# A change to a kernel

A Trainium2 kernel in raw Bass. Each change is traced through the code before it is run; then its result is given, and at the end why.

## The inputs

From the reference program:

~~~python
D_MODEL = 2048
BATCH = 1
SEQ = 256
DEPTH = 1
RMS_EPS = 1e-6
ATTN_HEADS = 16
ATTN_HEAD_DIM = 128
Q_LORA = 512
KV_LORA = 256
IDX_HEADS = 16
IDX_DIM = 64
INDEX_TOPK = 256
Q_BLOCK = 128
SSM_EXPAND = 2
SSM_INNER = SSM_EXPAND * D_MODEL
SSM_HEAD_DIM = 64
SSM_HEADS = SSM_INNER // SSM_HEAD_DIM
SSM_GROUPS = 8
SSM_HEADS_PER_GROUP = SSM_HEADS // SSM_GROUPS
SSM_STATE = 128
SSM_CONV = 4
SSM_CONV_DIM = SSM_INNER + 2 * SSM_GROUPS * SSM_STATE
SSM_CHUNK = 256
PEER_HEADS = 8
PEER_NKEYS = 128
PEER_EXPERTS = PEER_NKEYS * PEER_NKEYS
PEER_KEY_DIM = 128
PEER_TOPK = 16
PEER_BLOCK = 128
IN_WIDTHS = (Q_LORA, KV_LORA, IDX_DIM, IDX_HEADS, SSM_INNER, SSM_CONV_DIM, SSM_HEADS, D_MODEL, D_MODEL)
IN_WIDTH = sum(IN_WIDTHS)
IN_OFFSETS = tuple(int(o) for o in np.cumsum(IN_WIDTHS)[:-1])
kernel_name = "hybrid_dsa_mamba2_peer_block"
_drawn_inputs = setup_inputs
def setup_inputs(seed: int = 0) -> dict:
    key = jax.random.key(seed)
    ks = jax.random.split(key, 26)
    L = DEPTH
    f32 = jnp.float32
    def nrm(k, shape, fan_in):
        return jax.random.normal(k, shape, f32) * (fan_in ** -0.5)
    def gain(k, n):
        return 1.0 + 0.02 * jax.random.normal(k, (L, n), f32)
    dt0 = jnp.exp(jax.random.uniform(ks[13], (L, SSM_HEADS), f32, minval=float(np.log(1e-3)), maxval=float(np.log(1e-1))))
    return {
        "x": jax.random.normal(ks[0], (BATCH, SEQ, D_MODEL), f32),
        "g_norm1": gain(ks[1], D_MODEL),
        "w_in": nrm(ks[2], (L, D_MODEL, IN_WIDTH), D_MODEL),
        "g_cq": gain(ks[3], Q_LORA),
        "g_ckv": gain(ks[4], KV_LORA),
        "w_uq": nrm(ks[5], (L, Q_LORA, ATTN_HEADS * ATTN_HEAD_DIM), Q_LORA),
        "w_ukv": nrm(ks[6], (L, KV_LORA, ATTN_HEADS * 2 * ATTN_HEAD_DIM), KV_LORA),
        "g_qn": gain(ks[7], ATTN_HEAD_DIM),
        "g_kn": gain(ks[8], ATTN_HEAD_DIM),
        "w_iq": nrm(ks[9], (L, Q_LORA, IDX_HEADS * IDX_DIM), Q_LORA),
        "w_o_attn": nrm(ks[10], (L, ATTN_HEADS * ATTN_HEAD_DIM, D_MODEL), ATTN_HEADS * ATTN_HEAD_DIM),
        "conv_w": nrm(ks[11], (L, SSM_CONV, SSM_CONV_DIM), SSM_CONV),
        "conv_b": 0.02 * jax.random.normal(ks[12], (L, SSM_CONV_DIM), f32),
        "dt_bias": dt0 + jnp.log(-jnp.expm1(-dt0)),
        "a_log": jnp.log(jax.random.uniform(ks[14], (L, SSM_HEADS), f32, minval=1.0, maxval=16.0)),
        "d_skip": 1.0 + 0.1 * jax.random.normal(ks[15], (L, SSM_HEADS), f32),
        "g_ssm": gain(ks[16], SSM_INNER),
        "w_o_ssm": nrm(ks[17], (L, SSM_INNER, D_MODEL), SSM_INNER),
        "w_out": nrm(ks[18], (L, D_MODEL, D_MODEL), D_MODEL),
        "g_norm2": gain(ks[19], D_MODEL),
        "w_peer_q": nrm(ks[20], (L, D_MODEL, PEER_HEADS * 2 * PEER_KEY_DIM), D_MODEL),
        "peer_keys": nrm(ks[21], (L, PEER_HEADS, 2, PEER_NKEYS, PEER_KEY_DIM), PEER_KEY_DIM),
        "peer_u": nrm(ks[22], (L, PEER_EXPERTS, D_MODEL), D_MODEL),
        "peer_v": nrm(ks[23], (L, PEER_EXPERTS, D_MODEL), PEER_HEADS),
    }
def setup_inputs(seed=0):
    import zlib
    import numpy as np
    out = dict(_drawn_inputs(seed))
    spreads = {}
    factors = {'g_cq': 3.142,
     'g_ckv': 5.605,
     'g_qn': 6.281,
     'g_kn': 7.519,
     'g_ssm': 16.726,
     'conv_b': 3.958,
     'g_norm2': 7.468}
    for name, (base, spread) in spreads.items():
        noise = np.random.default_rng([zlib.crc32(name.encode()), seed]).standard_normal(out[name].shape)
        drawn = base * np.exp(spread * noise) if base else spread * noise
        out[name] = __import__('jax').numpy.asarray(drawn.astype(out[name].dtype))
    for name, factor in factors.items():
        out[name] = (out[name] * factor).astype(out[name].dtype)
    return out
~~~

## The kernel

This version passes the check below. Parts that the changes do not touch are left out, as marked.

~~~python
from contextlib import ExitStack
import concourse.bass as bass
from concourse import mybir
ALU = mybir.AluOpType
ACT = mybir.ActivationFunctionType
# ... lines 6 to 11 stand in the diff
BANK = 512
PIECE_KC = 2
RING = 4
AHEAD = RING - 1
# ... lines 16 to 21 stand in the diff
EPS = 1e-6
RSQRT_MAGIC = float(0x5F3759DF)
class Steps:
    def __init__(self, eng, sem):
        self.eng, self.sem, self.n, self.offset = eng, sem, 0, 0
    def mark(self, instruction):
        instruction.then_inc(self.sem, 1)
        self.n += 1
        return self.n
    def wait(self, n=None):
        self.eng.wait_ge(self.sem, self.offset + (self.n if n is None else n))
    def wait_apart(self, passed):
        self.wait()
        self.eng.sem_inc(passed, 1)
    def enter(self, index, per_trip, first=0):
        self.n -= first * per_trip
        self.start, self.per = self.n, per_trip
        self.offset, self.first = index * per_trip, first
# ... lines 40 to 42 left out
def hybrid_block(nc, x, g_norm1, w_in, g_cq, g_ckv, w_uq, w_ukv, g_qn, g_kn, w_iq, w_o_attn,
                 conv_w, conv_b, dt_bias, a_log, d_skip, g_ssm, w_o_ssm, w_out,
                 g_norm2, w_peer_q, peer_keys, peer_u, peer_v, out):
    T, D = x.shape[1], x.shape[2]
    NT = T // P
    KC = D // P
# ... lines 49 to 54 left out
    SH = dt_bias.shape[1]
    INNER = g_ssm.shape[1]
    SG = 8
    GH = SH // SG
    SHD = INNER // SH
# ... lines 60 to 62 left out
    TAPS = conv_w.shape[1]
    PH = peer_keys.shape[1]
    NK = peer_keys.shape[3]
    PK = 16
# ... lines 67 to 87 left out
    n_all = n_pq + 4 * KP
    assert all(n % RING == 0 for n in (n_idx, n_attn, J_P, n_ya, n_ssm, G_P, n_wout, n_pq, n_all))
    IN2 = KVL + IDXD + IDXH + SH
    def width_of(at):
        return BANK if at.per or at.k >= n_idx else (QL, IN2)[(at.k - n_first) // KP]
# ... lines 93 to 99 stand in the diff
        top[0] += (size + 31) // 32 * 32
# ... lines 101 to 115 stand in the diff
    rq_i = sb("rq_i", [P, 16], I32)
# ... lines 117 to 122 stand in the diff
    act_hi = sb("act_hi", [P, KC, T], F32R)
    act_lo = sb("act_lo", [P, KC, T], F32R)
    w_raw = sb("w_raw", [P, RING, PIECE_KC, BANK])
# ... lines 126 to 128 left out
    r_bc = top[0]
    bc_t = sb("bc_t", [P, 2 * SG, T])
    r_after_bc = top[0]
# ... lines 132 to 156 left out
    top[0] = r_qi
# ... lines 158 to 160 left out
    top[0] = r_attn_end
# ... lines 162 to 164 left out
    top[0] = r_after_bc
# ... lines 166 to 170 left out
    top[0] = r_attn_end
    ckvn = sb("ckvn", [P, NT, KVL])
    kidx2 = sb("kidx2", [P, NT, 2, IDXD])
    sp = sb("sp", [P, 8, NT * SH])
    x_junk2 = sb("x_junk2", [P, D])
    qi_lo = sb("qi_lo", [P, IDXH * IDXD // P, T], F32R)
    top[0] = r_after_bc
# ... lines 178 to 180 left out
    r_after_y = top[0]
# ... lines 182 to 195 left out
    UNITS = NT * PH
    top[0] = r_after_y
    x1 = sb("x1", [P, NT, D])
    r_keys = top[0]
    keys = sb("keys", [P, 2 * PH, P])
    top[0] = r_keys
    h2 = sb("h2", [P, NT, D])
    keys_t = sb("keys_t", [P, 2 * PH, NK])
    r_late = top[0]
    top[0] = r_bc
    gain2 = sb("gain2", [P, D])
    sq2 = sb("sq2", [P, NT, BANK])
    top[0] -= 4 * NT * BANK
    qp = sb("qp", [P, 2, 4, T])
# ... lines 210 to 215 stand in the diff
    top_f = sb("top_f", [P, 2, PK])
    cand = sb("cand", [P, PK, PK])
    pair_i = sb("pair_i", [P, PK], U32)
# ... lines 219 to 244 stand in the diff
        acc = [ctx.enter_context(nc.psum_tensor(f"acc{i}", [P, 2, BANK], F32)) for i in "AB"]
        A, B = acc
        small = ctx.enter_context(nc.psum_tensor("small", [P, 2, BANK], F32))
        pair_d = ctx.enter_context(nc.psum_tensor("pair_d", [P, 2, BANK], F32))
# ... lines 249 to 251 left out
        w_used = sem("w_used")
        acc_free_act = sem("acc_free_act")
        acc_free_dve = sem("acc_free_dve")
        small_full = sem("small_full")
# ... lines 256 to 302 left out
        h2_ready = sem("h2_ready")
        unit_ids = sem("unit_ids")
        top_ready = sem("top_ready")
        gate_exp = sem("gate_exp")
        u_landed = [sem(f"u_landed{i}") for i in range(U_RING)]
        v_landed = [sem(f"v_landed{i}") for i in range(V_RING)]
        u_free = sem("u_free")
        v_free = sem("v_free")
        v_ids = sem("v_ids")
# ... lines 312 to 318 stand in the diff
        U_first = 9
        U_idx = U_first + 4
# ... lines 321 to 326 left out
        G_U, G_ACT, G_DVE = 12, 10, 2
        sf_act_g, sf_dve_g = sf_act_j + J * J_ACT, sf_dve_j + J * J_DVE
        U_late = U_ssm + SG * G_U
# ... lines 330 to 336 left out
        af_dve_l, af_act_l = af_dve_g + 5 * SG, af_act_g + 2 * SG
        N_CONSTS = 7
        CQ_AT = (4, 5)
        FIRST_TOP = KP
# ... lines 341 to 347 stand in the diff
                    + sum(m % RING == k % RING and m <= k for m in gates))
        class At:
# ... lines 350 to 372 left out
        def _(sp):
# ... lines 374 to 424 left out
                        piece(n + 3 * KP + 2 * d + k, 2 * d + k, w_o_ssm, g * BANK + k * PIECE_KC * P, d * BANK)
            for base, w in ((n_wout, w_out), (n_pq, w_peer_q)):
# ... lines 427 to 436 stand in the diff
            def select(t, pattern, base, channel, fill):
                steps.wait()
                return pool.affine_select(out=t, in_=t, pattern=pattern, compare_op=ALU.is_ge, fill=fill,
                                          base=base, channel_multiplier=channel)
            steps.mark(pool.memset(ident[:, :], 0.0))
            steps.mark(pool.memset(tri[:, :], 1.0))
            steps.mark(pool.memset(ones[:, :], 1.0))
# ... lines 444 to 450 stand in the diff
            steps.mark(select(tri[:, :], [[1, P]], 0, -1, 0.0))
            for t in range(NT):
                steps.mark(select(causal[:, t, :], [[-1, T]], t * P, 1, -FAR))
# ... lines 454 to 460 stand in the diff
                pool.tensor_copy(cum_rhs0[:, i, :], t[:, :]).then_inc(consts, 1)
            for i in range(2):
# ... lines 463 to 466 left out
            with pool.Fori(0, J) as j:
                pool.wait_ge(acc_free_dve, j * J_AD + af_dve_j)
                pool.tensor_copy(conv_g[:, :, :], taps[:, :, bass.ds(j * 4 + XC, 4)]).then_inc(conv_g_ready, 1)
# ... lines 470 to 473 left out
            steps.wait()
# ... lines 475 to 496 left out
            for d in range(4):
                cols = slice(d * BANK, (d + 1) * BANK)
                pool.wait_ge(acc_free_dve, af_dve_l - 4 + d + 1)
                steps.mark(pool.tensor_tensor(yb[:, :, cols], yb[:, :, cols], gate_b[:, :, cols], ALU.mult))
                steps.wait()
                pool.tensor_tensor(ya[:, :, cols], ya[:, :, cols], yb[:, :, cols], ALU.add).then_inc(mixed, 1)
            pool.wait_ge(small_free_dve, sf_dve_l)
            pool.wait_ge(acc_free_dve, af_dve_l)
            for t in range(NT):
                pool.dma_start(x1[:, t, :], x[0, t * P:(t + 1) * P, :]).then_inc(late_landed[0], 16)
            pool.dma_start(keys[:, :, :], peer_keys[0].rearrange("h c k d -> k (h c) d")).then_inc(late_landed[1], 16)
            pool.dma_start(gain2[:, :], g_norm2[0:1, :].broadcast_to([P, D])).then_inc(late_landed[2], 16)
            def gather_u(u, k):
                n = PK * u + k
                if n >= U_RING:
# ... lines 512 to 518 stand in the diff
                if n >= V_RING:
# ... lines 520 to 543 stand in the diff
                slot = at.k % RING
                act.wait_ge(raw_landed[slot], at.landed())
                if at.per or at.k >= RING:
                    act.wait_ge(w_used, at.count(1 - RING))
                w = width_of(at)
                act.activation(w_hi[:, slot, :, 0:w], w_raw[:, slot, :, 0:w], ACT.Copy).then_inc(hi_split, 1)
# ... lines 550 to 552 left out
            def full(u):
                act.wait_ge(small_full, u + 1)
            def turn_hi(u, bank, dst, gain, first):
                full(u)
                for i in range(2):
                    ins = act.activation(dst[:, first + i, :], small[:, bank, i * T:(i + 1) * T], ACT.Copy,
                                         scale=1.0 if gain is None else gain[:, first + i:first + i + 1])
# ... lines 560 to 750 left out
            for n in range(4 * KP):
# ... lines 752 to 755 left out
                if b == 1 and k < 2:
                    for r in (2 * k, 2 * k + 1):
                        full(U_late + 8 + r)
                        act.activation(keys_t[:, 4 * r:4 * r + 4, :].rearrange("p c k -> p (c k)"),
                                       small[:, r % 2, :], ACT.Copy).then_inc(small_free_act, 1)
                if b and k in X1_AT:
# ... lines 762 to 768 stand in the diff
                for g in range(4):
                    for i in range(4):
                        ins = act.activation(v_eid[i * GROUP:(i + 1) * GROUP, u, :, g],
                                             eid[g * GROUP:(g + 1) * GROUP, u, 4 * i:4 * i + 4], ACT.Copy)
                ins.then_inc(v_ids, 1)
            def query_scores(b):
                for t in range(NT):
                    full(U_late + 20 + NT * b + t)
                    act.activation(sc[t][:, 4 * b:4 * b + 4, :].rearrange("p c k -> p (c k)"),
                                   small[:, t, :], ACT.Copy, scale=rstd[:, t:t + 1]).then_inc(small_free_act, 1)
            for n in range(4 * KP):
# ... lines 780 to 789 left out
                if k == KP - 1:
                    done(act, At(n_pq + n))
                    act.activation(qp[:, b % 2].rearrange("p c t -> p (c t)"),
                                   (A if b % 2 == 0 else B)[:, :, :].rearrange("p b n -> p (b n)"),
                                   ACT.Copy).then_inc(acc_free_act, 1)
            query_scores(3)
# ... lines 796 to 807 stand in the diff
            def split(at):
                slot = at.k % RING
# ... lines 810 to 816 left out
            def step(instruction):
                steps.mark(instruction)
                steps.wait()
# ... lines 820 to 1088 left out
            for n in range(4 * KP):
# ... lines 1090 to 1095 left out
                if k == KP - 1:
# ... lines 1097 to 1100 left out
                    dve.tensor_tensor(x1[:, :, cols], x1[:, :, cols], (A, B)[b % 2][:, :, :],
                                      ALU.add).then_inc(acc_free_dve, 1)
            def top_experts(u, between):
                t, h = u // PH, u % PH
                def wait():
                    steps.wait_apart(dve_passed)
                flat = cand[:, :, :].rearrange("p i j -> p (i j)")
                def best16(vals, idxs, tables):
                    for k in range(2):
                        e = slice(8 * k, 8 * k + 8)
                        for v, tb in zip(vals, tables):
                            steps.mark(dve.max(v[:, e], tb))
                        wait()
                        for v, ix, tb in zip(vals, idxs, tables):
                            steps.mark(dve.max_index(ix[:, e], v[:, e], tb))
                            if k == 0:
# ... lines 1117 to 1124 stand in the diff
                steps.mark(dve.tensor_copy(top_f[:, :, :], top_i[:, :, :]))
# ... lines 1126 to 1133 stand in the diff
                steps.wait()
                step(dve.tensor_copy(pair_f[:, :, :], pair_hl[:, :, :]))
# ... lines 1136 to 1165 stand in the diff
                for g in range(4):
                    tokens = slice(g * GROUP, (g + 1) * GROUP)
                    for i in range(4):
# ... lines 1169 to 1182 stand in the diff
                    ticked[0] += 1
            ticked = [0]
# ... lines 1185 to 1208 left out
            dotted = [4]
# ... lines 1210 to 1216 left out
            dotted = [12]
            def two_more():
                some_dots(0, dotted[0], 2)
                dotted[0] += 2
# ... lines 1221 to 1241 stand in the diff
                slot = at.k % RING
                pe.wait_ge(lo_split, at.count(1))
# ... lines 1244 to 1266 left out
            def transpose_to(out, in_, n=P):
                return pe.transpose(out, in_, ident[0:n, 0:n])
# ... lines 1269 to 1514 left out
            for n in range(4 * KP):
# ... lines 1516 to 1523 left out
                if k == 0 and b >= 2:
                    pe.wait_ge(acc_free_act, af_act_l + b - 1)
                piece(At(n_pq + n), BANK, (A, B)[b % 2], q_act_hi, q_act_lo, PIECE_KC * k, k == 0, k == KP - 1, True)
                if n < 2:
                    turn_x1(6 + n)
                if k == SCORES_AT and b:
# ... lines 1530 to 1539 stand in the diff
                    for c in range(4):
                        ps = ((A, B), (small, pair_d))[t][c // 2]
# ... lines 1542 to 1549 stand in the diff
_OUTS = [((1, 256, 2048), "float32")]
def kernel(**inputs):
    import numpy as _np
# ... lines 1553 to 1557 left out
    for name in _INS:
        a = _np.ascontiguousarray(inputs[name])
        arrays[f"in_{name}_dram"] = a
        args.append(nc.dram_tensor(f"in_{name}_dram", a.shape, _mybir.dt.from_np(a.dtype), kind="ExternalInput").ap())
    for i, (shape, dtype) in enumerate(_OUTS):
        dt = _mybir.dt.from_np(_np.dtype(dtype))
        args.append(nc.dram_tensor(f"out_{i}_dram", shape, dt, kind="ExternalOutput").ap())
# ... lines 1565 to 1568 left out
~~~

## The check

Each version is built for the chip and then run in the instruction-level simulator with its race detector on. The run must end, and the outputs must be finite and agree with the reference within bounds. A version can fail by a data race, a semaphore race, a deadlock, NaN or inf, wrong values, a read of memory that it has not written, or a refusal by the build. The simulator fills memory that was never written with NaN and refuses most reads of bytes that still belong to an earlier tile. The race detector takes semaphore waits and drains, with what follows from them, as order. Queue order serves between TensorE's matmuls and transposes, except in the row-tile case below; on another engine it does not order a compute instruction's write after an earlier compute instruction's read, whatever the distance. It also counts as data races, when nothing orders them, two engines on one PSUM bank and 32-partition quadrant, reads included; two matmuls from different row tiles of one tiling mode into one bank and quadrant; and two Pool instructions in which different Q7 cores both read or both write the same 16 partitions, the cores being counted from each operand's start partition. A wait on an engine's compute instruction covers its earlier compute instructions. Most reads of SBUF or PSUM bytes last written under another tensor's name are refused, padding included.

## Change 1, to the kernel above

~~~diff
--- before.py
+++ after.py
@@ -6,6 +6,7 @@
 AX = mybir.AxisListType
 F32 = mybir.dt.float32
 F32R = mybir.dt.float32r
+U8 = mybir.dt.uint8
 I32 = mybir.dt.int32
 U32 = mybir.dt.uint32
 P = 128
@@ -16,6 +17,8 @@
 U_RING = 4
 V_RING = 8
 GROUP = 32
+DENSE = 32
+LOT = 16
 NEG = -1.0e30
 FAR = 3.0e38
 TAKEN = -3.4e38
@@ -93,7 +96,7 @@
     top = [(nc.sbuf_base + 63) // 64 * 64]
     most = [0]
     def sb(name, shape, dtype=F32):
-        size = 4
+        size = 1 if dtype == U8 else 4
         for s in shape[1:]:
             size *= s
         t = nc.alloc_sbuf_tensor_at(name, shape, dtype, offset=top[0])
@@ -101,15 +104,17 @@
         most[0] = max(most[0], top[0])
         return t
     ident = sb("ident", [P, P])
+    r_ident_end = top[0]
     ident_r = sb("ident_r", [P, P], F32R)
     cum_rhs0 = sb("cum_rhs0", [P, 3, P], F32R)
     cum_rhs1 = sb("cum_rhs1", [P, 2, P], F32R)
     future_r = sb("future_r", [P, P], F32R)
     tri = sb("tri", [P, P])
     ones = sb("ones", [P, P])
-    iota16 = sb("iota16", [P, PK])
-    iota_i = sb("iota_i", [P, PK], I32)
+    r_consts = top[0]
+    iota = sb("iota", [P, P])
     COLS = 5 * CC + KC + XC + (QL + KVL) // P + 2 + KC
+    r_columns = top[0]
     columns = sb("columns", [P, COLS])
     steps_bc = sb("steps_bc", [P, 3, SH])
     rq_v = sb("rq_v", [P, 16])
@@ -117,6 +122,8 @@
     rq_a = sb("rq_a", [P, 16])
     ss = sb("ss", [P, 16])
     rstd = sb("rstd", [P, 16])
+    iota_i = sb("iota_i", [P, P], I32)
+    top[0] -= 4 * P
     per_head = sb("per_head", [P, 5, SH])
     da_split = sb("da_split", [P, 4, SH], F32R)
     r_act = top[0]
@@ -210,6 +217,7 @@
     top[0] = r_after_bc
     q_act_hi = sb("q_act_hi", [P, KC, T], F32R)
     q_act_lo = sb("q_act_lo", [P, KC, T], F32R)
+    r_sc_first = top[0]
     sc_first = sb("sc_first", [P, 2 * PH, NK])
     top_v = sb("top_v", [P, 2, PK])
     top_i = sb("top_i", [P, 2, PK], U32)
@@ -219,26 +227,57 @@
     pair_hl = sb("pair_hl", [P, 2, PK], U32)
     pair_f = sb("pair_f", [P, 2, PK])
     pick = sb("pick", [P, PK, PK])
-    part = sb("part", [P, 2, PK])
-    pair_v = sb("pair_v", [P, UNITS, PK])
+    pair_v = sb("pair_v", [P, 8, PK])
     g_max = sb("g_max", [P, UNITS])
     g_sum = sb("g_sum", [P, UNITS])
     g_inv = sb("g_inv", [P, 1])
+    first = sb("first", [P, UNITS, PK])
     eid = sb("eid", [P, UNITS, PK], U32)
+    v_eid = sb("v_eid", [P, UNITS, PK // 4, 4], U32)
     gate = sb("gate", [P, UNITS, PK])
-    dots = sb("dots", [P, UNITS, PK])
-    gelu = sb("gelu", [P, UNITS, PK])
-    assert top[0] <= r_after_y
+    dots = sb("dots", [P, 2, PK])
+    gelu = sb("gelu", [P, 2, PK])
+    share = sb("share", [P, 2, PK])
+    assert top[0] <= r_after_y, top[0] - r_after_y
     top[0] = r_late
+    r_sc_last = top[0]
     sc = [sc_first, sb("sc_last", [P, 2 * PH, NK])]
-    v_eid = sb("v_eid", [P, UNITS, PK // 4, 4], U32)
+    second = sb("second", [P, UNITS, PK])
     weight = sb("weight", [P, 2, PK // 4, 4, GROUP])
-    share = sb("share", [P, UNITS, PK])
+    top[0] = r_ident_end
+    one_first = sb("one_first", [P, 2, LOT, DENSE])
+    assert top[0] <= r_consts
+    top[0] = r_columns
+    picks_t = sb("picks_t", [P, 3, T])
+    gm = sb("gm", [P, UNITS, PK])
+    assert top[0] <= r_act
     top[0] = r_act
     u_slots = sb("u_slots", [P, U_RING, D])
     v_slots = sb("v_slots", [P, V_RING, D])
     assert U_RING * D * 4 <= 2 * KC * T * 4
-    assert top[0] <= r_after_bc and most[0] <= nc.sbuf_usable_end, most[0]
+    assert top[0] <= r_after_bc
+    top[0] = r_after_bc
+    h2_t = sb("h2_t", [P, KC, T])
+    ud = sb("ud", [P, 2, D])
+    top[0] = r_keys + 4 * NT * D
+    ut = sb("ut", [P, 2, 4, P])
+    junk = [None, sb("junk1", [P, 2, D], U8)]
+    top[0] = r_bc
+    junk[0] = sb("junk0", [P, 2, D], U8)
+    dense = []
+    for i, at_byte in enumerate((r_after_y, r_keys + 4 * D, r_sc_first, r_sc_last)):
+        top[0] = at_byte
+        dense.append(sb(f"dense{i}", [P, DENSE // 4, T]))
+    top[0] = r_after_bc + 4 * KC * T
+    h2_late = sb("h2_late", [P, D])
+    vd, one_second = [], []
+    for i, at_byte in enumerate((r_after_bc + 4 * D, r_after_bc, r_after_bc + 12 * D, r_after_y + 4 * D)):
+        top[0] = at_byte
+        vd.append(sb(f"vd{i}", [P, D]))
+    for i, at_byte in enumerate((r_after_bc + 12 * D, r_after_bc)):
+        top[0] = at_byte
+        one_second.append(sb(f"one_second{i}", [P, LOT, P]))
+    assert most[0] <= nc.sbuf_usable_end, most[0]
     with ExitStack() as ctx:
         def sem(name):
             return ctx.enter_context(nc.semaphore(name))
@@ -312,7 +351,28 @@
         shared = sem("shared")
         gelued = sem("gelued")
         weighed = sem("weighed")
-        merged = sem("merged")
+        h_full = sem("h_full")
+        h_turned = sem("h_turned")
+        x1_pushed = sem("x1_pushed")
+        ud_landed = [sem(f"ud_landed{i}") for i in range(2)]
+        ut_full = sem("ut_full")
+        ut_done = sem("ut_done")
+        ut_used = sem("ut_used")
+        d_taken = sem("d_taken")
+        hb_full = sem("hb_full")
+        hb_turned = sem("hb_turned")
+        normed = sem("normed")
+        picks_full = sem("picks_full")
+        picks_turned = sem("picks_turned")
+        squares = sem("squares")
+        second_ready = sem("second_ready")
+        first_ready = sem("first_ready")
+        g_full = sem("g_full")
+        g_taken = sem("g_taken")
+        vd_landed = [sem(f"vd_landed{i}") for i in range(4)]
+        vd_free = sem("vd_free")
+        merged_act = sem("merged_act")
+        merged_dve = sem("merged_dve")
         stored = sem("stored")
         U_turn_x = 1
         S0_dve = 1 + 8
@@ -341,7 +401,21 @@
         TOP_TICKS = 3
         X1_AT = (4, 5)
         SCORES_AT = 0
-        LEAD = 2
+        LEAD = PK + 4
+        FIRST_DENSE = NK - DENSE
+        LAST_GATHERED = FIRST_DENSE * NK - 1
+        QUARTERS = 4 * DENSE
+        EARLY_QUARTERS = 28
+        DENSE_UNITS = 5
+        LOTS = T // LOT
+        def top_units(u):
+            return (range(3), range(3, 7), range(7, 11), range(11, 14), range(14, 16))[u] if u < 5 else range(0)
+        def quarters_before(u, q):
+            n = QUARTERS - EARLY_QUARTERS
+            i = 4 * u + q
+            return n * (i + 1) // (4 * DENSE_UNITS) - n * i // (4 * DENSE_UNITS)
+        def halves_before(i):
+            return 2 * DENSE * min(i + 1, 29) // 29 - 2 * DENSE * min(i, 29) // 29
         def gate_loads(trips, k):
             gates = range(2 * KP, 3 * KP)
             return (trips * sum(m % RING == k % RING for m in gates)
@@ -427,10 +501,31 @@
                 with sp.Fori(0, 2) as d:
                     for k in range(2):
                         full_block(d * (2 * KP) + (base + k * KP), k * KP, w, d * (2 * BANK) + k * BANK)
-            for t in range(NT):
-                sp.wait_ge(merged, 2 * (t + 1))
-                sp.dma_start(out[0, t * P:(t + 1) * P, :], x1[:, t, :]).then_inc(stored, 16)
-            sp.wait_ge(stored, 16 * NT)
+            sp.wait_ge(w_used, n_all)
+            for b in range(DENSE):
+                if b >= 2:
+                    sp.wait_ge(ut_full, 4 * (b - 1))
+                sp.dma_start(ud[:, b % 2, :], peer_u[0, (FIRST_DENSE + b) * NK:(FIRST_DENSE + b + 1) * NK, :]
+                             ).then_inc(ud_landed[b % 2], 16)
+            for b in range(DENSE):
+                if b == 0:
+                    sp.wait_ge(hb_full, 4)
+                elif b == 1:
+                    sp.wait_ge(g_full, LOTS)
+                elif b == 3:
+                    sp.wait_ge(x1_pushed, NT)
+                elif b >= 4:
+                    sp.wait_ge(vd_free, b - 3)
+                sp.dma_start(vd[b % 4][:, :], peer_v[0, (FIRST_DENSE + b) * NK:(FIRST_DENSE + b + 1) * NK, :]
+                             ).then_inc(vd_landed[b % 4], 16)
+            sp.wait_ge(merged_act, 4)
+            sp.dma_start(out[0, 0:P, :], h2[:, 0, :]).then_inc(stored, 16)
+            for i in range(2):
+                cols = slice(i * 2 * BANK, (i + 1) * 2 * BANK)
+                sp.wait_ge(merged_act, 4 + i + 1)
+                sp.wait_ge(merged_dve, i + 1)
+                sp.dma_start(out[0, P:2 * P, cols], u_slots[:, 0, cols]).then_inc(stored, 16)
+            sp.wait_ge(stored, 16 * 3)
         @block.gpsimd
         def _(pool):
             steps = Steps(pool, pool_step)
@@ -444,7 +539,7 @@
             steps.mark(pool.memset(causal[:, :, :], FAR))
             steps.mark(pool.memset(keep_c[:, :], 0.0))
             steps.mark(pool.memset(keep[:, 0:P], 0.0))
-            steps.mark(pool.iota(iota_i[:, :], pattern=[[1, PK]], base=0, channel_multiplier=0))
+            steps.mark(pool.iota(iota_i[:, :], pattern=[[1, P]], base=0, channel_multiplier=0))
             steps.wait()
             steps.mark(pool.affine_select(out=ident[:, :], in_=ident[:, :], compare_op=ALU.not_equal, fill=1.0,
                                           base=0, pattern=[[-1, P]], channel_multiplier=1))
@@ -454,7 +549,7 @@
             steps.mark(select(keep_c[:, 0:P], [[-1, P]], 0, 1, NEG))
             steps.mark(select(keep_c[:, P:3 * P], [[-1, T]], P, 1, NEG))
             steps.mark(select(keep[:, 0:P], [[1, P]], 0, -1, NEG))
-            steps.mark(pool.tensor_copy(iota16[:, :], iota_i[:, :]))
+            steps.mark(pool.tensor_copy(iota[:, :], iota_i[:, :]))
             steps.wait()
             pool.tensor_copy(ident_r[:, :], ident[:, :]).then_inc(consts, 1)
             for i, t in enumerate((tri, ones, ones)):
@@ -512,7 +607,8 @@
                     pool.wait_ge(u_free, n - U_RING + 1)
                     pool.sem_inc(pool_passed, 1)
                 pool.indirect_dma_start(u_slots[:, n % U_RING, :], None, peer_u[0],
-                                        bass.IndirectOffsetOnAxis(ap=eid[:, u, k:k + 1], axis=0)
+                                        bass.IndirectOffsetOnAxis(ap=eid[:, u, k:k + 1], axis=0),
+                                        bounds_check=LAST_GATHERED if n >= U_RING else NK * NK - 1, oob_is_err=False
                                         ).then_inc(u_landed[n % U_RING], 16)
             def gather_v(u, m):
                 n = PK * u + m
@@ -520,24 +616,25 @@
                     pool.wait_ge(v_free, (n - V_RING) // 4 + 1)
                     pool.sem_inc(pool_passed, 1)
                 pool.indirect_dma_start(v_slots[:, n % V_RING, :], None, peer_v[0],
-                                        bass.IndirectOffsetOnAxis(ap=v_eid[:, u, m // 4, m % 4:m % 4 + 1], axis=0)
+                                        bass.IndirectOffsetOnAxis(ap=v_eid[:, u, m // 4, m % 4:m % 4 + 1], axis=0),
+                                        bounds_check=LAST_GATHERED if n >= V_RING else NK * NK - 1, oob_is_err=False
                                         ).then_inc(v_landed[n % V_RING], 16)
             pool.wait_ge(w_used, n_pq)
-            for u in range(LEAD):
-                pool.wait_ge(unit_ids, u + 1)
-                for k in range(PK):
-                    gather_u(u, k)
+            def next_u(n):
+                if n % PK == 0:
+                    pool.wait_ge(unit_ids, n // PK + 1)
+                gather_u(n // PK, n % PK)
+            for n in range(LEAD):
+                next_u(n)
             pool.wait_ge(w_used, n_all)
             pool.wait_ge(h2_ready, NT)
             pool.wait_ge(small_full, U_late + 20 + 4 * NT)
-            for u in range(UNITS):
-                if u + LEAD < UNITS:
-                    pool.wait_ge(unit_ids, u + LEAD + 1)
-                pool.wait_ge(v_ids, u + 1)
-                for k in range(PK):
-                    if u + LEAD < UNITS:
-                        gather_u(u + LEAD, k)
-                    gather_v(u, k)
+            for n in range(PK * UNITS):
+                if n + LEAD < PK * UNITS:
+                    next_u(n + LEAD)
+                if n % PK == 0:
+                    pool.wait_ge(v_ids, n // PK + 1)
+                gather_v(n // PK, n % PK)
         @block.scalar
         def _(act):
             def split(at):
@@ -762,7 +859,7 @@
                     x1_turn(2 * (b - 1) + X1_AT.index(k))
             def unit_softmax(u):
                 act.wait_ge(top_ready, u + 1)
-                act.activation(gate[:, u, :], pair_v[:, u, :], ACT.Exp, bias=g_max[:, u:u + 1],
+                act.activation(gate[:, u, :], pair_v[:, u % 8, :], ACT.Exp, bias=g_max[:, u:u + 1],
                                accum_out=g_sum[:, u:u + 1]).then_inc(gate_exp, 1)
             def spread_ids(u):
                 act.wait_ge(unit_ids, u + 1)
@@ -796,12 +893,85 @@
             spread_ids(0)
             unit_softmax(1)
             spread_ids(1)
-            for u in range(UNITS):
-                if u + LEAD < UNITS:
-                    unit_softmax(u + LEAD)
-                    spread_ids(u + LEAD)
+            for r in range(8):
+                act.wait_ge(h_full, r + 1)
+                act.activation(h2_t[:, 4 * (r % 4):4 * (r % 4) + 4, r // 4 * P:(r // 4 + 1) * P],
+                               small[:, r % 2, :].rearrange("p (c t) -> p c t", c=4), ACT.Copy).then_inc(h_turned, 1)
+            def take_quarter(i):
+                act.wait_ge(ut_full, i + 1)
+                if i >= 2:
+                    act.wait_ge(ut_used, i - 1)
+                act.activation(ut[:, i % 2, :, :].rearrange("p c e -> p (c e)"), small[:, i % 2, :],
+                               ACT.Copy).then_inc(ut_done, 1)
+            def take_block(b):
+                act.wait_ge(ut_used, 4 * (b + 1))
+                if b == 0:
+                    act.wait_ge(x1_pushed, 1)
+                if b == 2 * (DENSE // 4):
+                    act.wait_ge(unit_ids, PH)
+                if b == 3 * (DENSE // 4):
+                    act.wait_ge(unit_ids, UNITS)
+                act.activation(dense[b // (DENSE // 4)][:, b % (DENSE // 4), :],
+                               pair_d[:, b % 2, 0:T], ACT.Gelu).then_inc(d_taken, 1)
+            taken = [0]
+            def take_quarters(n):
+                for i in range(taken[0], taken[0] + n):
+                    if i + 1 < QUARTERS:
+                        take_quarter(i + 1)
+                    if i % 4 == 3:
+                        take_block(i // 4)
+                taken[0] += n
+            def unit_gelu(u):
                 act.wait_ge(u_free, PK * (u + 1))
-                act.activation(gelu[:, u, :], dots[:, u, :], ACT.Gelu).then_inc(gelued, 1)
+                act.activation(gelu[:, u % 2, :], dots[:, u % 2, :], ACT.Gelu).then_inc(gelued, 1)
+                for v in top_units(u):
+                    if v >= 2:
+                        unit_softmax(v)
+                        spread_ids(v)
+            def second_keys(j):
+                if j >= 2:
+                    act.wait_ge(g_full, j - 1)
+                for i in range(LOT):
+                    ins = act.activation(one_second[j % 2][:, i, :], iota[:, :], ACT.Square,
+                                         bias=picks_t[:, 2, j * LOT + i:j * LOT + i + 1])
+                ins.then_inc(squares, 1)
+                act.wait_ge(squares, j + 1)
+                act.activation(one_second[j % 2][:, :, :], one_second[j % 2][:, :, :], ACT.Relu, scale=-1.0,
+                               bias=iota[:, 1:2]).then_inc(second_ready, 1)
+            take_quarter(0)
+            take_quarters(EARLY_QUARTERS)
+            unit_gelu(0)
+            for u in range(PH):
+                if u == DENSE_UNITS:
+                    for r in range(4):
+                        act.wait_ge(hb_full, r + 1)
+                        act.activation(h2_late[:, r * BANK:(r + 1) * BANK], pair_d[:, r % 2, :],
+                                       ACT.Copy).then_inc(hb_turned, 1)
+                    for t in range(NT):
+                        act.wait_ge(picks_full, t + 1)
+                        act.activation(picks_t[:, 0:2, t * P:(t + 1) * P],
+                                       pair_d[:, t, 0:2 * P].rearrange("p (c t) -> p c t", c=2), ACT.Copy)
+                        act.activation(picks_t[:, 2, t * P:(t + 1) * P], pair_d[:, t, 2 * P:3 * P], ACT.Copy,
+                                       scale=-1.0).then_inc(picks_turned, 1)
+                    act.wait_ge(picks_turned, NT)
+                for q in range(4):
+                    if u < DENSE_UNITS:
+                        take_quarters(quarters_before(u, q))
+                    elif u < DENSE_UNITS + 2:
+                        for j in range(2):
+                            second_keys(8 * (u - DENSE_UNITS) + 2 * q + j)
+                    if q == 3:
+                        unit_gelu(u + 1)
+            for u in range(PH + 1, UNITS):
+                unit_gelu(u)
+            act.wait_ge(vd_free, DENSE)
+            for c in range(4):
+                act.activation(h2[:, 0, c * BANK:(c + 1) * BANK], (A, B)[c // 2][:, c % 2, :],
+                               ACT.Copy).then_inc(merged_act, 1)
+            act.wait_ge(v_free, 4 * UNITS)
+            for c in (0, 2):
+                act.activation(u_slots[:, 0, c * BANK:(c + 1) * BANK], (small, pair_d)[c // 2][:, 0, :],
+                               ACT.Copy).then_inc(merged_act, 1)
         @block.vector
         def _(dve):
             steps = Steps(dve, dve_step)
@@ -1117,8 +1287,6 @@
                                 steps.mark(dve.match_replace(tb, v[:, e], tb, TAKEN))
                         wait()
                 dve.wait_ge(small_free_act, sf_act_l + 4 + NT * (h // 2) + t + 1)
-                steps.mark(dve.tensor_copy(part[:, 0, :], iota16[:, :]))
-                wait()
                 best16([top_v[:, c, :] for c in range(2)], [top_i[:, c, :] for c in range(2)],
                        [sc[t][:, 2 * h + c, :] for c in range(2)])
                 between()
@@ -1126,8 +1294,8 @@
                 steps.mark(dve.tensor_tensor(cand[:, :, :], top_v[:, 0, :].unsqueeze(2).broadcast_to([P, PK, PK]),
                                              top_v[:, 1, :].unsqueeze(1).broadcast_to([P, PK, PK]), ALU.add))
                 wait()
-                best16([pair_v[:, u, :]], [pair_i], [flat])
-                dve.tensor_scalar(g_max[:, u:u + 1], pair_v[:, u, 0:1], -1.0, None, ALU.mult).then_inc(top_ready, 1)
+                best16([pair_v[:, u % 8, :]], [pair_i], [flat])
+                dve.tensor_scalar(g_max[:, u:u + 1], pair_v[:, u % 8, 0:1], -1.0, None, ALU.mult).then_inc(top_ready, 1)
                 between()
                 steps.mark(dve.tensor_scalar(pair_hl[:, 0, :], pair_i[:, :], 4, None, ALU.logical_shift_right))
                 steps.mark(dve.tensor_scalar(pair_hl[:, 1, :], pair_i[:, :], PK - 1, None, ALU.bitwise_and))
@@ -1136,30 +1304,41 @@
                 picks = (pick, cand)
                 for c in range(2):
                     steps.mark(dve.tensor_tensor(picks[c][:, :, :], pair_f[:, c, :].unsqueeze(2).broadcast_to([P, PK, PK]),
-                                                 iota16[:, :].unsqueeze(1).broadcast_to([P, PK, PK]), ALU.is_equal))
+                                                 iota[:, 0:PK].unsqueeze(1).broadcast_to([P, PK, PK]), ALU.is_equal))
                 steps.wait()
                 for c in range(2):
                     steps.mark(dve.tensor_tensor(picks[c][:, :, :], picks[c][:, :, :],
                                                  top_f[:, c, :].unsqueeze(1).broadcast_to([P, PK, PK]), ALU.mult))
                 steps.wait()
                 for c in range(2):
-                    steps.mark(dve.tensor_reduce(part[:, c, :], picks[c][:, :, :], AX.X, ALU.add))
+                    steps.mark(dve.tensor_reduce((first, second)[c][:, u, :], picks[c][:, :, :], AX.X, ALU.add))
                 steps.wait()
-                dve.scalar_tensor_tensor(eid[:, u, :], part[:, 0, :], float(NK), part[:, 1, :], ALU.mult,
+                dve.scalar_tensor_tensor(eid[:, u, :], first[:, u, :], float(NK), second[:, u, :], ALU.mult,
                                          ALU.add).then_inc(unit_ids, 1)
             def some_dots(u, first, n):
                 for k in range(first, first + n):
                     i = PK * u + k
                     dve.wait_ge(u_landed[i % U_RING], (i // U_RING + 1) * 16)
+                    if i >= 2:
+                        dve.wait_ge(u_free, i - 1)
+                    if i == PK:
+                        dve.wait_ge(small_full, U_late + 20 + 4 * NT)
+                    if i == PK * PH:
+                        dve.wait_ge(hb_turned, 4)
                     slot = u_slots[:, i % U_RING, :]
-                    dve.tensor_tensor_reduce(slot, slot, h2[:, u // PH, :], 1.0, 0.0, ALU.mult, ALU.add,
-                                             dots[:, u, k:k + 1]).then_inc(u_free, 1)
-            def weights_of(u):
+                    dve.tensor_tensor_reduce(junk[min(u, 1)][:, i % 2, :], slot,
+                                             h2[:, 0, :] if u < PH else h2_late[:, :], 1.0, 0.0, ALU.mult, ALU.add,
+                                             dots[:, u % 2, k:k + 1]).then_inc(u_free, 1)
+            def norm_gate(u):
                 dve.wait_ge(gate_exp, u + 1)
                 step(dve.reciprocal(g_inv[:, 0:1], g_sum[:, u:u + 1]))
+                step(dve.tensor_scalar(gate[:, u, :], gate[:, u, :], g_inv[:, 0:1], None, ALU.mult))
+                dve.scalar_tensor_tensor(gm[:, u, :], first[:, u, :], float(FIRST_DENSE), gate[:, u, :], ALU.is_lt,
+                                         ALU.mult).then_inc(normed, 1)
+            def weights_of(u):
+                dve.wait_ge(normed, u + 1)
                 dve.wait_ge(gelued, u + 1)
-                dve.scalar_tensor_tensor(share[:, u, :], gelu[:, u, :], g_inv[:, 0:1], gate[:, u, :], ALU.mult,
-                                         ALU.mult).then_inc(shared, 1)
+                dve.tensor_tensor(share[:, u % 2, :], gelu[:, u % 2, :], gm[:, u, :], ALU.mult).then_inc(shared, 1)
                 dve.wait_ge(shared, u + 1)
                 if u >= 2:
                     dve.wait_ge(v_free, 4 * (u - 1))
@@ -1169,14 +1348,25 @@
                         ins = dve.tensor_tensor(
                             weight[i * GROUP:(i + 1) * GROUP, u % 2, :, g, :],
                             ident[tokens, tokens].unsqueeze(1).broadcast_to([GROUP, 4, GROUP]),
-                            share[tokens, u, 4 * i:4 * i + 4].unsqueeze(2).broadcast_to([GROUP, 4, GROUP]), ALU.mult)
+                            share[tokens, u % 2, 4 * i:4 * i + 4].unsqueeze(2).broadcast_to([GROUP, 4, GROUP]), ALU.mult)
                 ins.then_inc(weighed, 1)
-            def merge(t):
-                dve.wait_ge(v_free, 4 * PH * (t + 1))
-                for i, ps in enumerate(((A, B), (small, pair_d))[t]):
-                    cols = x1[:, t, i * 2 * BANK:(i + 1) * 2 * BANK]
-                    dve.tensor_tensor(cols, cols, ps[:, :, :].rearrange("p b n -> p (b n)"),
-                                      ALU.add).then_inc(merged, 1)
+            def first_keys(j):
+                lot = slice(j * LOT, (j + 1) * LOT)
+                o = one_first[:, j % 2, :, :]
+                if j >= 2:
+                    dve.wait_ge(g_full, j - 1)
+                step(dve.tensor_tensor(o, iota[:, FIRST_DENSE:NK].unsqueeze(1).broadcast_to([P, LOT, DENSE]),
+                                       picks_t[:, 0, lot].unsqueeze(2).broadcast_to([P, LOT, DENSE]), ALU.is_equal))
+                dve.tensor_tensor(o, o, picks_t[:, 1, lot].unsqueeze(2).broadcast_to([P, LOT, DENSE]),
+                                  ALU.mult).then_inc(first_ready, 1)
+            def gate_lot(j):
+                dve.wait_ge(g_full, j + 1)
+                gates = small[:, j % 2, :].rearrange("p (t b) -> p b t", b=DENSE)
+                n = DENSE // 4
+                for i in range(4):
+                    o = dense[i][:, :, j * LOT:(j + 1) * LOT]
+                    ins = dve.tensor_tensor(o, o, gates[:, i * n:(i + 1) * n, :], ALU.mult)
+                ins.then_inc(g_taken, 1)
             def next_tick():
                 if ticked[0] < 4 * KP:
                     tick(At(n_pq + ticked[0]))
@@ -1221,21 +1411,39 @@
             top_experts(2, two_more)
             for u in range(1, UNITS):
                 some_dots(u, 0, 4)
+                for v in top_units(u - 1):
+                    norm_gate(v)
                 weights_of(u - 1)
                 dotted = [4]
-                def four_dots():
-                    some_dots(u, dotted[0], 4)
-                    dotted[0] += 4
-                if u + LEAD < UNITS:
-                    top_experts(u + LEAD, four_dots)
-                else:
-                    four_dots()
-                    four_dots()
-                some_dots(u, 12, 4)
-                if u == PH + LEAD:
-                    merge(0)
+                def dots_to(n):
+                    some_dots(u, dotted[0], n - dotted[0])
+                    dotted[0] = n
+                calls = 2 * len(top_units(u))
+                called = [0]
+                def between():
+                    called[0] += 1
+                    dots_to(4 + 12 * called[0] // calls)
+                for v in top_units(u):
+                    top_experts(v, between)
+                if u == DENSE_UNITS + 1:
+                    dve.wait_ge(picks_turned, NT)
+                    first_keys(0)
+                    first_keys(1)
+                if 0 <= u - DENSE_UNITS - 1 < 2:
+                    for i in range(8):
+                        j = 8 * (u - DENSE_UNITS - 1) + i
+                        dots_to(4 + 12 * (i + 1) // 8)
+                        if j == 0:
+                            dve.wait_ge(d_taken, DENSE)
+                        gate_lot(j)
+                        if j + 2 < LOTS:
+                            first_keys(j + 2)
+                dots_to(PK)
             weights_of(UNITS - 1)
-            merge(1)
+            dve.wait_ge(v_free, 4 * UNITS)
+            for c in (1, 3):
+                dve.tensor_copy(u_slots[:, 0, c * BANK:(c + 1) * BANK], (small, pair_d)[c // 2][:, 1, :]
+                                ).then_inc(merged_dve, 1)
         @block.tensor
         def _(pe):
             def piece(at, width, acc_out, hi, lo, kc, first, last, channels):
@@ -1530,10 +1738,100 @@
                     key_scores(b - 1)
             key_scores(3)
             pe.wait_ge(small_free_act, sf_act_l + 4 + 4 * NT)
+            pe.wait_ge(h2_ready, NT)
+            for r in range(8):
+                if r >= 2:
+                    pe.wait_ge(h_turned, r - 1)
+                for c in range(4):
+                    k = 4 * (r % 4) + c
+                    ins = transpose_to(small[:, r % 2, c * P:(c + 1) * P], h2[:, r // 4, k * P:(k + 1) * P])
+                ins.then_inc(h_full, 1)
+            def push_x1(t, banks):
+                for c in range(4):
+                    ins = pe.matmul(banks[c // 2][:, c % 2, :], ident[:, :], x1[:, t, c * BANK:(c + 1) * BANK],
+                                    start=True, stop=False)
+                ins.then_inc(x1_pushed, 1)
+            pe.wait_ge(acc_free_act, af_act_l + 4)
+            push_x1(0, (A, B))
+            pe.wait_ge(h_turned, 8)
+            def turn_quarter(i):
+                b, q = i // 4, i % 4
+                pe.wait_ge(ud_landed[b % 2], (b // 2 + 1) * 16)
+                if i >= 2:
+                    pe.wait_ge(ut_done, i - 1)
+                for c in range(4):
+                    k = 4 * q + c
+                    ins = transpose_to(small[:, i % 2, c * P:(c + 1) * P], ud[:, b % 2, k * P:(k + 1) * P])
+                ins.then_inc(ut_full, 1)
+            quartered = [0]
+            def dense_quarters(n):
+                for i in range(quartered[0], quartered[0] + n):
+                    b, q = i // 4, i % 4
+                    if i + 1 < QUARTERS:
+                        turn_quarter(i + 1)
+                    pe.wait_ge(ut_done, i + 1)
+                    if q == 0 and b >= 2:
+                        pe.wait_ge(d_taken, b - 1)
+                    for c in range(4):
+                        ins = pe.matmul(pair_d[:, b % 2, 0:T], ut[:, i % 2, c, :], h2_t[:, 4 * q + c, :],
+                                        start=q == 0 and c == 0, stop=q == 3 and c == 3)
+                    ins.then_inc(ut_used, 1)
+                quartered[0] += n
+            def turn_late():
+                pe.wait_ge(d_taken, DENSE)
+                for r in range(4):
+                    if r >= 2:
+                        pe.wait_ge(hb_turned, r - 1)
+                    for c in range(4):
+                        ins = transpose_to(pair_d[:, r % 2, c * P:(c + 1) * P], h2_t[:, 4 * r + c, P:2 * P])
+                    ins.then_inc(hb_full, 1)
+                pe.wait_ge(normed, UNITS)
+                for t in range(NT):
+                    pe.wait_ge(hb_turned, t + 3)
+                    for c, of in enumerate((first, gate, second)):
+                        ins = transpose_to(pair_d[:, t, c * P:(c + 1) * P],
+                                           of[:, t * PH:(t + 1) * PH, :].rearrange("p u k -> p (u k)"))
+                    ins.then_inc(picks_full, 1)
+            def scatter_gates(j):
+                pe.wait_ge(second_ready, j + 1)
+                pe.wait_ge(first_ready, j + 1)
+                if j >= 2:
+                    pe.wait_ge(g_taken, j - 1)
+                for i in range(LOT):
+                    ins = pe.matmul(small[:, j % 2, i * DENSE:(i + 1) * DENSE], one_second[j % 2][:, i, :],
+                                    one_first[:, j % 2, i, :], start=True, stop=True)
+                ins.then_inc(g_full, 1)
+            halved = [0]
+            def dense_halves(n):
+                for i in range(halved[0], halved[0] + n):
+                    b, t = i // 2, i % 2
+                    if t == 0:
+                        pe.wait_ge(vd_landed[b % 4], (b // 4 + 1) * 16)
+                    for c in range(4):
+                        ins = pe.matmul(((A, B), (small, pair_d))[t][c // 2][:, c % 2, :],
+                                        dense[b // (DENSE // 4)][:, b % (DENSE // 4), t * P:(t + 1) * P],
+                                        vd[b % 4][:, c * BANK:(c + 1) * BANK], start=False, stop=t == 0 and b == DENSE - 1)
+                    if t == 1:
+                        ins.then_inc(vd_free, 1)
+                halved[0] += n
+            turn_quarter(0)
+            dense_quarters(EARLY_QUARTERS)
             for u in range(UNITS):
                 t, h = u // PH, u % PH
-                pe.wait_ge(weighed, u + 1)
+                if u == DENSE_UNITS:
+                    turn_late()
+                if u == PH:
+                    pe.wait_ge(g_taken, LOTS)
+                    pe.wait_ge(picks_turned, NT)
+                    push_x1(1, (small, pair_d))
                 for q in range(4):
+                    if u < DENSE_UNITS:
+                        dense_quarters(quarters_before(u, q))
+                    elif u < DENSE_UNITS + 2:
+                        for j in range(2):
+                            scatter_gates(8 * (u - DENSE_UNITS) + 2 * q + j)
+                    if q == 0:
+                        pe.wait_ge(weighed, u + 1)
                     n = PK * u + 4 * q
                     for g in range(4):
                         pe.wait_ge(v_landed[(n + g) % V_RING], ((n + g) // V_RING + 1) * 16)
@@ -1542,8 +1840,10 @@
                         for g in range(4):
                             ins = pe.matmul(ps[g * GROUP:(g + 1) * GROUP, c % 2, :], weight[:, u % 2, q, g, :],
                                             v_slots[:, (n + g) % V_RING, c * BANK:(c + 1) * BANK],
-                                            start=h == 0 and q == 0, stop=h == PH - 1 and q == 3)
+                                            start=False, stop=u == UNITS - 1 and q == 3)
                     ins.then_inc(v_free, 1)
+                    if t == 1:
+                        dense_halves(halves_before(4 * h + q))
 _INS = ["x", "g_norm1", "w_in", "g_cq", "g_ckv", "w_uq", "w_ukv", "g_qn", "g_kn", "w_iq", "w_o_attn",
         "conv_w", "conv_b", "dt_bias", "a_log", "d_skip", "g_ssm", "w_o_ssm", "w_out",
         "g_norm2", "w_peer_q", "peer_keys", "peer_u", "peer_v"]
~~~

### Trace

1. Diff in order.
- U8 dtype, DENSE=32, LOT=16. `iota` [P,P] replaces `iota16`. `iota_i` overlays the start of `per_head`.
- `part` goes. `pair_v` becomes an 8-ring; `dots`, `gelu`, `share` become 2-rings. `first`, `second`, `gm`, `picks_t`, `one_first` are new.
- New overlays: `h2_t`, `ud`, `ut`, `junk`, `dense`, `h2_late`, `vd`, `one_second`.
- New semaphores. LEAD becomes 20 gathers. Sync loads `ud` and `vd` and stores the output.
- Pool gathers get `bounds_check`. ACT, DVE and PE gain the dense path (experts 12288 and up). x1 enters PSUM through `ident`.

2. Space. The late block before `r_after_y`: -128 (part) -512 -896 -896 +1024 (first) +1024 (v_eid) +128 (share) = -256 bytes. After `r_late`: +1024 -1024 -1024 = -1024. The constants grow by 512-64-64 = 384, moving everything alike. `one_first` needs 4096 of 4608 bytes up to `r_consts`, over ident_r, cum_rhs0/1, future_r and tri. `picks_t` + `gm` take 4096 bytes, and da_split alone adds 1024 at the end of that range, after 1280 for per_head. The limit itself cannot be totalled from the printed lines.

3. Does `iota_i` collide with `per_head`? Pool writes it, waits, copies it to `iota`, waits again, and only then gives its `consts` increments. The first writer of `per_head` is in lines left out, so this stays open.

4. Skipped rows. For n<4 (u) and n<8 (v) the bound is 16383, so every slot is filled under its own name. Later out-of-range rows keep finite old data. Their dot goes through Gelu and is multiplied by `gm`, which is 0 where first >= 96. The v weight is then 0 too. Finite times 0 is harmless.

5. `junk0` lies at `r_bc`, inside the span `v_slots` may reach (it ends at or before `r_after_bc`). Could gather_v overwrite it during unit 0's dots? Before gather_v(0), Pool issues gather_u(20), which waits `u_free` >= 17. All 16 unit 0 dots are complete by then. `junk1` sits on the second half of `keys_t`; i==16 waits `small_full` at the last score. Two-deep reuse is held by `u_free, i-1`.

6. Rings. pair_v: unit 8 is ranked at u=2, unit 0 normed at u=1; unit 14 at u=4 reuses unit 6, normed at u=2. dots[u%2]: unit u-2's gelu was awaited in weights_of(u-2) one iteration earlier. gelu[u%2]: ACT waits 16(u+1) dots, later on DVE than the share read of u-2. share: the `u_free` waits cover the older weight reads. `weight` waits v_free 4(u-1).

7. Removing the `part` copy takes a wait_apart with it. top_v's old reader (the cand add) has its own wait; top_i's has `steps.wait()`. cand's last reader, the reduce, is also awaited. Nothing needed the removed one.

8. Deadlock at dense block 16? 100 quarters over 20 slots is 5 each. Block 16 ends at i=67, slot 7 (u=1,q=3), where ACT waits unit_ids 8. DVE makes unit 7 at u=2 and needs gate_exp 7, gelued 2 (both given at unit_gelu(1)) and dots to index 38. next_u(38) follows gather_v(17), needing v_free 3, PE u=0,q=2. PE gets there.

9. Block 24: i=99, slot 14 (u=3,q=2), unit_ids 16. DVE at u=4 needs gate_exp 14 and gelued 4, both given at unit_gelu(3), and dots to index 79. next_u(79) follows gather_v(58), v_free 13: PE u=3,q=0, after quarters below 93, which ACT has served. No cycle.

10. Lots. DVE u=6 before gate_lot(6) has 96+14=110 dots. Lot 6 needs PE u=5,q=3, so gather_v(91), so next_u(111), u_free 108: met. Lot 4 needs u_free 104, and 107 are done; lot 2 needs 100, and 104 are done. The last dots there, index 111, follow gather_v(90), v_free 21 = PE u=5,q=0. first_keys(j+2) follows gate_lot(j), and PE waits g_taken j-1. At u=7, gate_lot(8) needs gather_v(95), u_free 112: met. ACT's unit_gelu(6) follows second_keys(7), g_full 6.

11. Overlays. dense0 on x1[:,0]: x1_pushed 1. dense1 on h2[:,1]: only PE's h2 transposes read it, awaited by h_full; later dots use `h2_late`. dense2 on sc_first: unit_ids 8. dense3 on sc_last: unit_ids 16. h2_late on ud slot 0: hb_full, after d_taken 32. one_second[1] on h2_t: hb_full 4. vd0: hb_full 4; vd1 and vd2: g_full 16; vd3 on x1[:,1]: x1_pushed 2. From b=4, vd_free b-3 frees block b-4. `ud` b waits ut_full 4(b-1), so block b-2 is read.

12. PSUM. small bank i%2 waits ut_done i-1; pair_d bank b%2 waits d_taken b-1. Lots: g_taken j-1. A/B: acc_free_act, then push_x1(0) with start=True over all 512 columns of each bank, so later start=False matmuls add. small/pair_d at u=8: g_taken 16 and picks_turned 2, then a full start=True. The 16 scatters in one bank each use start=True on disjoint 32 columns; `first_mm` clears bits, not data (the Trainium skill's PSUM page), and nothing accumulates. At the end ACT reads bank 0 and DVE bank 1 of small and pair_d, after v_free 64.

13. Values. second key: Relu(1-(iota-second)^2) is exactly one-hot on integers; `iota[:,1:2]` is 1. first key: is_equal with iota[96:128], times the normed gate. The matmul over 8 heads x 16 picks sums repeats. Output index is [second, token*32+b], and `p (t b) -> p b t` matches dense[b//8][:,b%8]. 64 halves are done by i=28, with b=31 last, so both token tiles receive all 32 blocks. x1 arrives once per tile.

14. Operands. The U8 output of tensor_tensor_reduce is in SBUF and never read; the sum goes to fp32 `dots`. One PSUM input at most for each DVE instruction. Gates go through partitions alike. Final stores: merged_act 4 for tile 0, then 5 and 6 with merged_dve 1 and 2, matching c=0,2 and c=1,3.

15. Weighing: no printed line gives a fault. The riskiest new access is `junk0` under the v ring, closed by `pool.wait_ge(u_free, n - U_RING + 1)` at n=20 ahead of gather_v(0). Residual doubt lies in `iota_i` over `per_head` and in the unseen space limit. The forecast is a pass.

Verdict before the run: it passes the check (chance of passing: 75 in 100).

### Result

The version passed the check. It also gave the right result on a Trainium2 chip.

## Why change 1 passed

A near version failed with a data race:

~~~text
RaceCondition: Single-core race (core 0)
WRITE(junk0_165) without proper synchronization with prior op WRITE(junk0_165) which is DVE instruction #1349, but this WRITE is only synchronized with DVE instructions through #1347.
Prior Instruction I-7410 : DVE TENSOR_TENSOR_REDUCE wait:S[u_landed0]>=16 out=[dt.bfloat16@junk0_165_set:[[2048, 128], [1, 2048]], dt.float32@dots_150_set:[[32, 128], [1, 1]]] in=[dt.float32@u_slots_159_set:[[8192, 128], [1, 2048]], dt.float32@h2_126_set:[[4096, 128], [1, 2048]], 0, 1] isa_opcode=174 verify=True op_name=TENSOR_TENSOR_REDUCE rd1_en=True subdim=0 shape=CustomDveShape.TTSS imm2=0.0 row=1 perf_max=0 stateful=False 
[cut]
~~~

From that version to this one (the hunks that bear on the fault; 4 others are left out):

~~~diff
--- before.py
+++ after.py
@@ -7,5 +7,5 @@
 F32 = mybir.dt.float32
 F32R = mybir.dt.float32r
-BF16 = mybir.dt.bfloat16
+U8 = mybir.dt.uint8
 I32 = mybir.dt.int32
 U32 = mybir.dt.uint32
@@ -97,5 +97,5 @@
     most = [0]
     def sb(name, shape, dtype=F32):
-        size = 2 if dtype == BF16 else 4
+        size = 1 if dtype == U8 else 4
         for s in shape[1:]:
             size *= s
@@ -262,7 +262,7 @@
     top[0] = r_keys + 4 * NT * D
     ut = sb("ut", [P, 2, 4, P])
-    junk = [None, sb("junk1", [P, D], BF16)]
+    junk = [None, sb("junk1", [P, 2, D], U8)]
     top[0] = r_bc
-    junk[0] = sb("junk0", [P, D], BF16)
+    junk[0] = sb("junk0", [P, 2, D], U8)
     dense = []
     for i, at_byte in enumerate((r_after_y, r_keys + 4 * D, r_sc_first, r_sc_last)):
@@ -1320,4 +1320,6 @@
                     i = PK * u + k
                     dve.wait_ge(u_landed[i % U_RING], (i // U_RING + 1) * 16)
+                    if i >= 2:
+                        dve.wait_ge(u_free, i - 1)
                     if i == PK:
                         dve.wait_ge(small_full, U_late + 20 + 4 * NT)
@@ -1325,5 +1327,5 @@
                         dve.wait_ge(hb_turned, 4)
                     slot = u_slots[:, i % U_RING, :]
-                    dve.tensor_tensor_reduce(junk[min(u, 1)][:, :], slot,
+                    dve.tensor_tensor_reduce(junk[min(u, 1)][:, i % 2, :], slot,
                                              h2[:, 0, :] if u < PH else h2_late[:, :], 1.0, 0.0, ALU.mult, ALU.add,
                                              dots[:, u % 2, k:k + 1]).then_inc(u_free, 1)
~~~

The easiest place to break is the dot products' throwaway output. Each `dve.tensor_tensor_reduce` writes a whole junk row that nobody reads, so no data dependence orders two of them.

The printed code alternates halves with `junk[min(u, 1)][:, i % 2, :]` and waits `dve.wait_ge(u_free, i - 1)` from i = 2. Dot 2 waits for `u_free` 1, so dot 0 has finished. Dot 255 waits for 254, so dot 253 has.

The near version had one bf16 row and lacked that wait. Its prior op is #1349, with `wait:S[u_landed0]>=16` and output `junk0_165`. By ring slot and count that is dot 0. The later write was ordered only through #1347; it is likely dot 1, which the cut message does not name. Waiting on a `u_landed` semaphore orders the load, not the previous DVE write.

The space is unchanged: 2048 bf16 elements and 2 x 2048 one-byte elements are both 4096 bytes a partition. The element type only pays for the second half.

The rule comes from the message and the stated check: queue order does not order two DVE writes to the same bytes. Nothing reads junk, so no wrong result on a chip is shown for the near version (not run).

The trace in hindsight. The forecast was right. Step 5 reached the deciding line with "Two-deep reuse is held by `u_free, i-1`", though step 15 ranked a different access, `junk0` under the v ring, as the riskiest. That one also closes: gather 20 waits for 20 - 4 + 1 = 17 dots.

Recounted: 100 quarters give 5 per slot; i = 67 falls in slot 7 and i = 99 in slot 14; before lot 6 there are 110 dots against the 108 needed.

Step 3 (`iota_i` over `per_head`) and step 2 (the space limit) were left open on unprinted lines. The result settles both for this version.

To carry over. When a reduction on the Vector engine also writes a throwaway tensor, trace that output like any other: each reuse of its bytes needs a wait or an explicit drain that covers the previous write, and in the near version the wait on the incoming load did not give it.
